# A change to a kernel

A Trainium2 kernel in raw Bass. Each change is traced through the code before it is run; then its result is given, and at the end why.

## The inputs

From the reference program:

~~~python
D_MODEL = 1024
BATCH = 1
SEQ = 256
DEPTH = 1
MEM_LEN = 256
HEAD_DIM = 64
N_HEADS = D_MODEL // HEAD_DIM
N_KV_GROUPS = 4
HEADS_PER_GROUP = N_HEADS // N_KV_GROUPS
CMP_BLOCK = 32
CMP_STRIDE = 16
SEL_BLOCK = 64
SEL_TOP_N = 16
WINDOW = 512
Q_BLOCK = 128
SEL_Q_CHUNK = 16
CONV_CH = D_MODEL
CONV_WIDTH = 31
X_HEADS = 4
X_HEAD_DIM = D_MODEL // X_HEADS
D_FF = int(math.ceil(8 * D_MODEL / 3 / 256)) * 256
REL_BUCKETS = 32
REL_MAX_DIST = 128
EPS = 1e-6
SPLIT_SIZES = (
    2 * CONV_CH,
    N_HEADS * HEAD_DIM,
    N_KV_GROUPS * HEAD_DIM,
    N_KV_GROUPS * HEAD_DIM,
    N_KV_GROUPS * HEAD_DIM,
    N_KV_GROUPS * HEAD_DIM,
    N_KV_GROUPS * HEAD_DIM,
    N_KV_GROUPS * HEAD_DIM,
    3 * N_HEADS,
    D_MODEL,
    D_MODEL,
)
N_IN = sum(SPLIT_SIZES)
SPLIT_POINTS = tuple(int(v) for v in np.cumsum(SPLIT_SIZES)[:-1])
D_MIX = D_MODEL
D_A = D_MIX // 2
D_B = D_MIX - D_A
A_GROUPS = 8
A_GROUP_DIM = D_A // A_GROUPS
CHUNK = 128
B_HEADS = 8
N_KEYS = 128
def setup_inputs(seed=0):
    out = dict(first_inputs(seed))
    for name, value in second_inputs(seed + 1).items():
        if name != "x":
            out[name + "_2"] = value
    return out
def setup_inputs(seed=0):
    import zlib
    import numpy as np
    out = dict(_drawn_inputs(seed))
    spreads = {}
    factors = {'norm_mix_g': 3.104,
     'conv_ln_g': 2.726,
     'norm_x_g': 6.649,
     'ln_v_g_2': 10.55,
     'ln_v_b_2': 9.861,
     'b_spatial_2': 10.412,
     'out_norm_a_g_2': 10.774,
     'out_norm_b_g_2': 10.305,
     'norm2_g_2': 9.936,
     'final_norm_g_2': 8.178,
     'conv_dw_b': 3.234,
     'conv_ln_b': 4.726,
     'norm_ffn_g': 4.305}
    for name, (base, spread) in spreads.items():
        noise = np.random.default_rng([zlib.crc32(name.encode()), seed]).standard_normal(out[name].shape)
        drawn = base * np.exp(spread * noise) if base else spread * noise
        out[name] = __import__('jax').numpy.asarray(drawn.astype(out[name].dtype))
    for name, factor in factors.items():
        out[name] = (out[name] * factor).astype(out[name].dtype)
    return out
~~~

## The kernel

This version passes the check below. Parts that the changes do not touch are left out, as marked.

~~~python
from contextlib import ExitStack
import math
import numpy as np
import concourse.bass as bass
from concourse import mybir
F32 = mybir.dt.float32
F32R = mybir.dt.float32r
BF16 = mybir.dt.bfloat16
U32 = mybir.dt.uint32
ALU = mybir.AluOpType
ACT = mybir.ActivationFunctionType
AX = mybir.AxisListType.X
P = 128
S = 256
TT = S // P
D = 1024
KC = D // P
RING = 4
# ... lines 19 to 21 left out
G, R, HD = 4, 4, 64
# ... lines 23 to 30 left out
NEXP = 128
EARLY = NEXP // 2
TB = 4
ACT_ROWS = 2
BLOCKS = S // TB
STAGES = [("xk", 8), ("uconv", 16), ("kc", 2), ("vc", 2), ("q", 8), ("ks", 2), ("kw", 2), ("gates", 1), ("v", 4),
          ("gattn", 8), ("gconv", 8), ("xv", 8), ("pwout", 16), ("xq", 8), ("xo", 8),
          ("ffn", 3 * FC), ("va", 4), ("q2", 4), ("k2", 4), ("ua", 4), ("v2", 4), ("wout2", 8),
          ("wq2", 2 * PH), ("expert_u", NEXP), ("expert_v", NEXP)]
# ... lines 40 to 45 left out
def build(nc, stream, xT_d, memT_d, cols_d, dw_d, onehot_d, relb_d, pos_d, w1_d, w2_d, ident_d, iota_d,
          lnv_d, rope_d, wsT_d, bs_d, lc_d, skT_d, fg_d, out_d):
    ctx = ExitStack()
    with ctx:
        def sb(name, shape, dt=F32):
            return ctx.enter_context(nc.sbuf_tensor(name, shape, dt))
        def sem(name):
            return ctx.enter_context(nc.semaphore(name))
# ... lines 54 to 60 left out
        arena = sb("arena", [P, P * S])
# ... lines 62 to 65 left out
        routeT = sb("routeT", [P, 3, S])
        hot = sb("onehots", [P, 2, TB, P])
# ... lines 68 to 83 left out
        hf = at(2048, KC, S)
        sq = at(4096, KC, S)
        cacc = at(6144, KC, S)
        qT = at(8192, KC, S)
        kcT, vcT, ksT, kwT = (at(10240 + 512 * n, 2, S) for n in range(4))
        vrows = at(12288, TT, 512)
        gcon = at(13312, KC, S)
        gatt = at(15360, KC, S)
        bias = at(17408, NH, 384)
        mem2 = at(17408, KC, S)
        w1 = at(13312, 2, CMP_BLOCK // 2, HD)
        z = [at(15360, G + 1, S), at(29936, G + 1, S)]
        kx = at(23552, KC, S)
        vx = at(25600, TT, D)
        vconv = at(27648, KC, CONV_W - 1 + S)
        prob = at(29936, 2, 800)
        dw = at(31536, KC, CONV_W)
        w2 = at(31784, 2, P)
        cmid = at(32040, 2, G * NCMP)
        posterm = at(32160, 2)
        kcmp = at(32164, 2 * NCMP)
        gates = at(32194, 3, NH, TT)
        gates_by_row = act2[0:3 * NH, 0, :]
        vcmp = at(32290, 2, P)
        mean2 = at(32546, KC, 2)
        cols = at(32568, 11, KC)
        gate = at(6144, 2, S)
        csum = at(25600, S)
        whole = [at(10240, D), at(26624, D)]
        onehot = at(6144, 512)
        relb = at(6656, NH)
        brow = at(6688, 512)
        pT = at(4096, 2, 2, 512)
        xprob = at(29936, 2, 512)
        xpT = at(4096, 2, 512)
        ua, va = at(6144, TT, 512), at(7168, TT, 512)
        q2, k2, v2 = (at(8192 + 1024 * n, TT, 512) for n in range(3))
        wsT = at(11264, 8, P)
        lnv = at(12288, 2, 512)
        rope = at(13312, TT, 2, 32)
        bs = at(13440, 8)
        stat = at(13448, 32)
        qk2T = at(13824, 2, 4, S)
        lc = at(15872, TT, S)
        mix = at(16384, 2, TT, 512)
        tmpA = at(18432, TT, 512)
        tmpB = at(19456, TT, 512)
        prob2 = at(20480, 2, 512)
        pT2 = at(21504, 8, 512)
        rinv8 = at(13480, 8, 2)
        qq = at(16384, 2 * PH, S)
        eq = at(16384, 2048).bitcast(BF16).rearrange("p (k j n) -> p k j n", k=2, j=TOPK)
        prod = at(18432, 2048).bitcast(BF16).rearrange("p (k j n) -> p k j n", k=2, j=TOPK)
        steps = at(29072, 1024).bitcast(BF16).rearrange("p (j n) -> p j n", j=TOPK)
        sc = at(20480, TT, 2 * PH, NK)
        cand = at(20480, TT * PH, TOPK, TOPK)
        rest = at(24576, 256)
        val = at(24832, TT, PH, 2, TOPK)
        idx = at(25344, TT, PH, 2, TOPK).bitcast(U32)
        idxb = at(25856, 256).bitcast(BF16).rearrange("p (t k j h) -> p t k j h", t=TT, k=2, j=TOPK)
        cval = at(26368, TT * PH, TOPK)
        cidx = at(26624, TT * PH, TOPK).bitcast(U32)
        cpart = at(26880, 2, TT * PH * TOPK).bitcast(U32)
        cpartb = at(27392, 256).bitcast(BF16).rearrange("p (t k a h) -> p t k a h", t=TT, k=2, a=TOPK)
        pick = at(27904, 3, TT, PH * TOPK)
        psm = at(28672, TT * PH)
        iota = at(28688, P)
        skT = at(28816, 2, P)
# ... lines 152 to 157 stand in the diff
        fin = at(0, TT, D)
        fsq = at(2048, TT, D)
        fg = hot[:].rearrange("p q t i -> p (q t i)")
        bank = [ctx.enter_context(nc.psum_tensor(f"bank{b}", [P, 512], F32)) for b in range(8)]
        bias_d = nc.dram_tensor("bias_rows", [NH, 512], F32, kind="Internal")
        landed = [sem(f"unit_landed{s}") for s in range(RING)]
        hi_ready = sem("hi_ready")
        first_half_hi, first_half_lo = sem("first_half_hi"), sem("first_half_lo")
        lo_ready = sem("lo_ready")
        unit_done = sem("unit_done")
        bank_free = [sem(f"bank_free{b}") for b in range(8)]
        act_seq, dve_seq, pool_seq = sem("act_seq"), sem("dve_seq"), sem("pool_seq")
        consts_in, const2_in, lnv_in = sem("consts_in"), sem("const2_in"), sem("lnv_in")
        x_in, mem2_in, mem_in = sem("x_in"), sem("mem_reloaded"), [sem("mem_first"), sem("mem_second")]
        onehot_in = sem("onehot_in")
        w1_in = sem("w1_in")
        init = sem("init")
        norm_sq = sem("norm_sq")
        col_sum = sem("col_sum")
        col_std = sem("col_std")
        rows_summed = sem("rows_summed")
        silu_done = sem("silu_done")
        ffn_prod = sem("ffn_prod")
        norm_sum = sem("norm_sum")
        norm_out = sem("norm_out")
        opnd_hi = sem("opnd_hi")
        opnd_ready = sem("opnd_ready")
        opnd_used = sem("opnd_used")
        brow_done = sem("brow_done")
        brow_sb = sem("brow_sb")
        brow_out = sem("brow_out")
        bias_in = [sem("bias_even_pairs"), sem("bias_odd_pairs")]
        z_in = [sem("kc_shifted"), sem("vc_shifted")]
        gate_sig = sem("gate_sig")
        branch_gates = sem("branch_gates")
        cmp_h = sem("cmp_h")
        cmp_o = sem("cmp_o")
        taps, first_taps = sem("taps"), sem("first_taps")
        scores = sem("scores")
        exped = sem("exped")
        scale_ready = sem("scale_ready")
        scaled = [sem("even_scaled"), sem("odd_scaled")]
        probsT = sem("probsT")
        attended = sem("attended")
        conv_sum = sem("conv_sum")
        conv_cent = sem("conv_cent")
        conv_sq = sem("conv_sq")
        csum_done = sem("csum_done")
        csum_seq = sem("csum_seq")
        y_split = sem("y_split")
        wout_bank = sem("wout_bank")
        conv_var = sem("conv_var")
        conv_ln = sem("conv_ln")
        conv_act = sem("conv_act")
        y_ready = sem("y_ready")
        xs = sem("xs")
        xs_max = sem("xs_max")
        xs_rinv = sem("xs_rinv")
        xs_scaled = sem("xs_scaled")
        xpt = sem("xpt")
        xo_done = sem("xo_done")
        xo_ready = sem("xo_ready")
        xo_bank = sem("xo_bank")
        hid_hi = sem("hid_hi")
        hid_ready = sem("hid_ready")
        stat_ready = sem("stat_ready")
        stat_std = sem("stat_std")
        ln2 = sem("ln2")
        mixed = sem("mixed")
        roped = sem("roped")
        qk_t = sem("qk_t")
        s2 = sem("s2")
        s2_exp = sem("s2_exp")
        p2t = sem("p2t")
        o2 = sem("o2")
        mix_ready = sem("mix_ready")
        mix_t = sem("mix_t")
        mix_split = sem("mix_split")
        wout2_bank = sem("wout2_bank")
        ffn_bank = sem("ffn_bank")
        sk_s = sem("sk_s")
        routed = sem("routed")
        route_t = sem("route_t")
        c_exp = sem("c_exp")
# ... lines 242 to 248 stand in the diff
        tile_half = sem("tile_half")
        late_gated = sem("late_gated")
        wall_ps = sem("wall_ps")
        ehid_hi = sem("ehid_hi")
        ehid_ready = sem("ehid_ready")
        fin_bank, fin_sq = sem("fin_bank"), sem("fin_sq")
        fin_out = sem("fin_out")
        fg_in = sem("fg_in")
        stored = sem("stored")
        U = FIRST
        (O_MEM, O_MIX, O_XV, O_CONV, O_Y, O_X, O_XO, O_FFN, O_2, O_MIX2, O_PEER, O_EXP) = range(12)
        WHOLE = [U["gattn"] + n for n in range(2, 16, 2)]
        FIRST_USE = [U[n] for n in ("xk", "uconv", "xv", "pwout", "pwout", "xq", "xo", "ffn", "va", "wout2", "wq2", "expert_u")]
        FROM_PSUM = (O_Y, O_XO, O_MIX2)
        READY = [KC * (k + 1 - sum(f < k for f in FROM_PSUM)) for k in range(12)]
        (N_MIX, N_X, N_FFN, N_2, N_PEER) = range(5)
        SQUARED = [1 + KC * (k - 1) for k in range(6)]
        RELEASED = {O_MIX: 0, O_XV: KC - 1, O_EXP: 2 * (KC - 1)}
        uses, filled, base = [0] * 8, {}, {}
        def pwout_unit(kind, n):
            return U["pwout"] + PWOUT.index((kind, n))
        def emptied(eng, name):
            b, n = filled[name]
            eng.wait_ge(bank_free[b], n)
        block = ctx.enter_context(nc.Block())
        @block.sync
        def _(sp):
            def load(u, slot, guarded):
                if guarded:
                    sp.wait_ge(lo_ready, u - RING + 1)
                src = stream[u] if isinstance(u, int) else stream[bass.ds(u, 1)].rearrange("a p n -> p (a n)")
                sp.dma_start(raw[:, slot, :], src).then_inc(landed[slot], 16)
            for half in range(2):
                c = slice(half * KC // 2, (half + 1) * KC // 2)
                sp.dma_start(hf[:, c, :], memT_d[:, c, :]).then_inc(mem_in[half], 16)
                load(half, half, False)
            for u in range(2, RING):
                load(u, u, False)
            body = (UNITS - RING) // RING
            with sp.Fori(0, body) as i:
                for s in range(RING):
                    load(i * RING + (RING + s), s, True)
            for u in range(RING * (body + 1), UNITS):
                load(u, u % RING, True)
            for t in range(TT):
                for half in range(2):
                    n0 = slice(half * 512, (half + 1) * 512)
                    sp.wait_ge(fin_out, 2 * t + half + 1)
                    sp.dma_start(out_d[t * P:(t + 1) * P, n0], fin[:, t, n0]).then_inc(stored, 16)
            sp.wait_ge(stored, 32 * TT)
        @block.tensor
        def _(pe):
            def take(b, name=None):
                if uses[b]:
                    pe.wait_ge(bank_free[b], uses[b])
                uses[b] += 1
                if name is not None:
                    filled[name] = (b, uses[b])
            def drained(*banks):
                for b in banks:
                    pe.wait_ge(bank_free[b], uses[b])
            def unit(u):
                pe.wait_ge(lo_ready, u + 1)
            def three(out, wh, wl, xh, xl, start, stop, **kw):
                pe.matmul(out, wh, xh, start=start, stop=False, **kw)
                pe.matmul(out, wh, xl, start=False, stop=False, **kw)
                return pe.matmul(out, wl, xh, start=False, stop=stop, **kw)
            def side_by_side(b, slot, c, start, stop):
# ... lines 317 to 635 left out
            def ffn_up(u, slot, b, free):
                pe.wait_ge(lo_ready, u + 1)
                if free is not None:
                    pe.wait_ge(bank_free[b], free)
# ... lines 640 to 654 left out
            def ffn_four(i, first=False):
                for k in range(4):
                    b = 4 + 2 * ((k + 1) % 2)
                    for n in range(2):
                        had = uses[b + n] + (1 if (k + 1) % 2 == 0 else 0) + k // 2
# ... lines 660 to 665 left out
            base["ffn"] = uses[4:8]
# ... lines 667 to 674 left out
            for n in range(2):
                ffn_up(u + n, (u + n) % RING, 6 + n, uses[6 + n] + f // 2)
            for b in (4, 5, 6, 7):
                uses[b] += FC // 2
# ... lines 679 to 773 left out
            mix_transposes(0)
            for h in range(5, 8):
                values2(h)
            for n in range(3):
                mix_out(n)
            mix_transposes(1)
            for n in range(3, 8):
                mix_out(n)
            def subkey_scores(hp):
                b = 6 + hp % 2
                emptied(pe, ("wq2", hp))
                take(b, ("sk", hp))
                for t in range(TT):
                    m = pe.matmul(bank[b][:, t * NK:(t + 1) * NK], qq[:, hp, t * P:(t + 1) * P], skT[:, hp % 2, :],
                                  start=True, stop=True)
                m.then_inc(sk_s, 1)
            take(4, ("wq2", 0))
            take(5, ("wq2", 1))
            project_two(U["wq2"], (4, 5), O_PEER)
            for n in range(2 * PH):
                if n >= 2:
                    project_cols(U["wq2"] + n, 4 + n % 2, ("wq2", n), last=n == 2 * PH - 1)
                if n == 1:
                    norm(N_PEER, 7)
                if n == 9:
                    pe.wait_ge(norm_out, 2 * KC)
                    take(7, ("cols", N_PEER))
                    for t in range(TT):
                        m = pe.transpose(bank[7][:, t * P:(t + 1) * P], std[:, t * P:(t + 1) * P], ident[:])
                    m.then_inc(col_sum, 1)
                if n:
                    subkey_scores(n - 1)
                if n == 2:
                    for t in range(TT):
                        for half in range(2):
                            b = 2 * t + half
                            take(b)
                            for j in range(4):
                                pe.matmul(bank[b][:, j * P:(j + 1) * P], xT[:, 4 * half + j, t * P:(t + 1) * P], ident[:],
                                          start=j == 0, stop=False, skip_group_check=True)
            def expert_up(u, slot, b, free, first=None):
                pe.wait_ge(lo_ready, u + 1)
                pe.wait_ge(bank_free[b], free)
                for c in range(KC):
                    c0 = slice(c * P, (c + 1) * P)
                    if first is not None:
                        chunk_ready(first, c)
                    m = three(bank[b][:, 0:S], w_hi[:, slot, c0], w_lo[:, slot, c0], a_hi[:, c, :], a_lo[:, c, :],
                              c == 0, c == KC - 1)
                m.then_inc(unit_done, 1)
            u0 = U["expert_u"]
            def early_four(i, first=None):
                for k in range(RING):
                    b = 4 + k % 2
                    expert_up(i * RING + (u0 + k), (u0 + k) % RING, b, i * 2 + (uses[b] + k // 2), first if k == 0 else None)
                    if first is not None and k == 0:
                        subkey_scores(2 * PH - 1)
            early_four(0, O_EXP)
            with pe.Fori(1, EARLY // RING - 1) as i:
                early_four(i)
            for t in range(TT):
                pe.wait_ge(routed, 1)
                take(6 + t, ("route", t))
                for n in range(3):
                    m = pe.transpose(bank[6 + t][:, n * P:(n + 1) * P], pick[:, n, t, :], ident[:])
                m.then_inc(route_t, 1)
            early_four(EARLY // RING - 1)
            for b in (4, 5):
# ... lines 842 to 850 stand in the diff
                for j in range(TB):
                    m = pe.matmul(bank[6 + q][:, j * NEXP:(j + 1) * NEXP], hot[:, q, j, :], row_hot[q][j],
                                  start=True, stop=True)
                m.then_inc(wall_ps, 1)
            def late_up(u, slot, b, free):
                pe.wait_ge(lo_ready, u + 1)
                pe.wait_ge(bank_free[b], free)
                for c in range(KC):
                    m = side_by_side(b, slot, c, c == 0, c == KC - 1)
# ... lines 860 to 870 stand in the diff
            base["late"] = uses[4:8]
            def down_half(slot, par, t, half, last=False):
                t0 = slice(t * P, (t + 1) * P)
                n0 = slice(half * 512, (half + 1) * 512)
                o = bank[2 * t + half][:, :]
                pe.matmul(o, h_hi[:, par, t0], w_hi[:, slot, n0], start=False, stop=False, skip_group_check=True)
                pe.matmul(o, h_hi[:, par, t0], w_lo[:, slot, n0], start=False, stop=False, skip_group_check=True)
                return pe.matmul(o, h_lo[:, par, t0], w_hi[:, slot, n0], start=False, stop=last, skip_group_check=True)
            def expert_down(u, slot, n, par):
                pe.wait_ge(lo_ready, u + 1)
                pe.wait_ge(ehid_ready, n + 1)
                for t in range(TT):
                    for half in range(2):
                        m = down_half(slot, par, t, half)
                m.then_inc(unit_done, 1)
            def last_two(u, n):
                for t in range(TT):
                    for half in range(2):
                        for k in range(2):
                            if t == 0 and half == 0:
                                pe.wait_ge(lo_ready, u + k + 1)
                                pe.wait_ge(ehid_ready, n + k + 1)
                            m = down_half((u + k) % RING, (n + k) % 2, t, half, last=k == 1)
                        m.then_inc(fin_bank, 1)
            u0 = U["expert_v"]
            with pe.Fori(0, NEXP // RING - 1) as i:
                for k in range(RING):
                    expert_down(i * RING + (u0 + k), (u0 + k) % RING, i * RING + k, k % 2)
            for n in range(NEXP - RING, NEXP - 2):
                expert_down(u0 + n, (u0 + n) % RING, n, n % 2)
            last_two(u0 + NEXP - 2, NEXP - 2)
        @block.gpsimd
        def _(pool):
            pool.wait_ge(landed[1], 16)
            pool.dma_start(xT, xT_d).then_inc(x_in, 16)
            pool.dma_start(onehot[0:32], onehot_d).then_inc(onehot_in, 16)
            pool.dma_start(relb[0:32], relb_d).then_inc(onehot_in, 16)
            pool.dma_start(cols[:, 0:10, :], cols_d).then_inc(consts_in, 16)
            pool.dma_start(ident[:], ident_d).then_inc(consts_in, 16)
            pool.dma_start(dw, dw_d).then_inc(consts_in, 16)
            pool.memset(ones[:], 1.0 / D).then_inc(init, 1)
            pool.memset(eps[:], EPS).then_inc(init, 1)
            pool.memset(vconv[:, :, 0:CONV_W - 1], 0.0).then_inc(init, 1)
            for kv in range(2):
                pool.memset(z[kv][:, G, :], 0.0).then_inc(pool_seq, 1)
            emptied(pool, "brow")
            pool.wait_ge(brow_sb, 1)
            pool.dma_start(bias_d.ap(), brow[0:NH]).then_inc(brow_out, 16)
            pool.wait_ge(brow_out, 16)
            def bias_rows(pair):
                rows = bass.AP(bias_d, 2 * pair * 512 + 1, [[1, P], [512, 2], [1, 384]])
                pool.dma_start(bias[:, 2 * pair:2 * pair + 2, :], rows).then_inc(bias_in[pair % 2], 16)
            bias_rows(0)
            pool.wait_ge(pool_seq, 2)
            pool.dma_start(w2[0:HD, 0, 0:HD], w2_d[0]).then_inc(w1_in, 16)
            pool.dma_start(w2[0:HD, 0, HD:P], w2_d[0]).then_inc(w1_in, 16)
            pool.dma_start(w2[HD:P, 1, 0:HD], w2_d[1]).then_inc(w1_in, 16)
            for kv in range(2):
                pool.dma_start(z[kv][0:HD, G, 0:CMP_BLOCK], pos_d[kv]).then_inc(w1_in, 16)
                pool.dma_start(z[kv][HD:P, G, 0:CMP_BLOCK - 1], pos_d[kv][:, 1:CMP_BLOCK]).then_inc(w1_in, 16)
            for kv, (name, src) in enumerate((("kc", kcT), ("vc", vcT))):
                for j in range(2):
                    emptied(pool, (name, j))
                for odd in range(2):
                    r = slice(odd * HD, (odd + 1) * HD)
                    pool.dma_start(z[kv][0:HD, odd:G:2, :], src[r, :, :]).then_inc(z_in[kv], 16)
                    pool.dma_start(z[kv][HD:P, odd:G:2, 0:S - 1], src[r, :, 1:S]).then_inc(z_in[kv], 16)
            bias_rows(1)
            for kv in range(2):
                pool.wait_ge(unit_done, U["uconv"] + 14 + 3 * kv)
                pool.dma_start(w1[:, kv, :, :].rearrange("p a b -> p (a b)"), w1_d[kv]).then_inc(w1_in, 16)
            for hh in range(NH):
                s = hh % 2
                if s and hh < NH - 1:
                    pool.wait_ge(scale_ready, hh + 1)
                    pool.wait_ge(exped, hh + 1)
                    for b in range(3):
                        for t in range(TT):
                            n0, n1 = [(0, P), (P, 384)][t] if b < 2 else (t * NCMP, (t + 1) * NCMP)
                            v = prob[:, s, 384 * b + n0:384 * b + n1]
                            ins = pool.tensor_scalar(v, v, rinv[:, s, 2 * b + t:2 * b + t + 1], 1.0, ALU.mult, ALU.mult)
                    ins.then_inc(scaled[s], 1)
                if hh == NH - 2:
                    for b in (1, 0):
                        emptied(pool, ("s", b, NH - 1))
                        emptied(pool, ("s", b, NH - 2))
                    pool.dma_start(mem2, memT_d).then_inc(mem2_in, 16)
                if s and hh // 2 + 2 < NH // 2:
                    bias_rows(hh // 2 + 2)
                for pair, after_head in enumerate((1, 3, 9)):
                    if hh == after_head:
                        pool.wait_ge(taps, 2 * (CONV_W - 1) * (pair + 1))
                        if pair == 0:
                            pool.tensor_tensor(csum, cacc[:, 0, :], cacc[:, 1, :], ALU.add).then_inc(csum_seq, 1)
                        else:
                            pool.wait_ge(csum_seq, 2 * pair - 1)
                            pool.tensor_tensor(csum, csum, cacc[:, 2 * pair, :], ALU.add).then_inc(csum_seq, 1)
                            pool.wait_ge(csum_seq, 2 * pair)
                            pool.tensor_tensor(csum, csum, cacc[:, 2 * pair + 1, :], ALU.add).then_inc(csum_seq, 1)
            for h in range(XH):
                pool.wait_ge(xs_rinv, h + 1)
                emptied(pool, ("xs", h))
                for t in range(TT):
                    v = xprob[:, h % 2, t * S:(t + 1) * S]
                    ins = pool.tensor_scalar(v, v, rinv[:, h % 2, t:t + 1], 1.0, ALU.mult, ALU.mult)
                ins.then_inc(xs_scaled, 1)
            pool.wait_ge(norm_sum, 3)
            for dst, src in ((wsT, wsT_d), (rope, rope_d), (bs, bs_d), (lc, lc_d), (skT, skT_d), (iota, iota_d)):
                pool.dma_start(dst, src).then_inc(const2_in, 16)
            for n in range(2):
                pool.dma_start(lnv[:, n, :], lnv_d[n:n + 1, :].to_broadcast([P, 512])).then_inc(lnv_in, 16)
# ... lines 982 to 997 stand in the diff
        def _(act):
            rounded, seq = [0], [0]
            def hi(u, slot):
                act.wait_ge(landed[slot], (u - slot) * (16 // RING) + 16)
                if not isinstance(u, int) or u >= RING:
                    act.wait_ge(unit_done, u - RING + 1)
                dst = whole[u // 2 % 2] if isinstance(u, int) and u in WHOLE else w_hi[:, slot, :]
                act.activation(dst, raw[:, slot, :], ACT.Copy).then_inc(hi_ready, 1)
            def hi_to(n):
                for u in range(rounded[0], min(n, UNITS)):
                    hi(u, u % RING)
                rounded[0] = max(rounded[0], n)
            def after(ins):
                ins.then_inc(act_seq, 1)
                seq[0] += 1
                act.wait_ge(act_seq, seq[0])
            def from_unit(u):
                hi_to(u + RING)
                act.wait_ge(unit_done, u + 1)
            def copy_cols(name, n, dst, scale=1.0, func=ACT.Copy):
                from_unit(U[name] + n)
                b, _ = filled[(name, n)]
                act.activation(dst, bank[b][:, 0:S], func, scale=scale).then_inc(bank_free[b], 1)
            def copy_rows(name, first, dst, scale=1.0, func=ACT.Copy):
                from_unit(first + 3)
                for t in range(TT):
                    b, _ = filled[(name, t)]
                    act.activation(dst[t], bank[b][:, :], func, scale=scale).then_inc(bank_free[b], 1)
            def norm(k, b=3):
                act.wait_ge(norm_sum, k + 1)
                act.activation(std[:], bank[b][:, 0:S], ACT.Sqrt, bias=eps[:, 0:1]).then_inc(bank_free[b], 1)
            def sqrt_ahead():
                act.activation(spare[:], eps[:], ACT.Sqrt)
            def squares(c):
                act.activation(sq[:, c, :], xT[:, c, :], ACT.Square).then_inc(norm_sq, 1)
            def residual_squares(name):
                for j in range(KC):
                    hi_to(U[name] + j + RING)
                    emptied(act, (name, j))
                    squares(j)
            def operand(k, source, ready):
                hi_to(FIRST_USE[k] + RING - 2)
                for c in range(KC):
                    if c < KC - 1:
                        act.wait_ge(opnd_used, RELEASED[k] + c + 1)
                    else:
                        act.wait_ge(unit_done, FIRST_USE[k])
                    ready(c)
                    act.activation(a_hi[:, c, :], source(c), ACT.Copy).then_inc(opnd_hi, 1)
                hi_to(FIRST_USE[k] + RING - 1)
            def normed_operand(k, n):
                operand(k, lambda c: hf[:, c, :], lambda c: act.wait_ge(norm_out, KC * n + c + 1))
            def row_std(v, n):
                act.wait_ge(stat_ready, n)
                act.activation(v, v, ACT.Sqrt, bias=eps[:, 0:1]).then_inc(stat_std, 1)
            for half in range(2):
                act.wait_ge(mem_in[half], 16)
                for c in range(half * KC // 2, (half + 1) * KC // 2):
                    act.activation(a_hi[:, c, :], hf[:, c, :], ACT.Copy).then_inc(opnd_hi, 1)
                if half == 0:
                    act.wait_ge(landed[0], 16)
                    act.activation(w_hi[:, 0, 0:D // 2], raw[:, 0, 0:D // 2], ACT.Copy).then_inc(first_half_hi, 1)
                    act.activation(w_hi[:, 0, D // 2:D], raw[:, 0, D // 2:D], ACT.Copy).then_inc(hi_ready, 1)
                    rounded[0] = 1
                hi_to(half + 1)
            hi_to(RING - 1)
            for j in range(8):
                if j == 7:
# ... lines 1066 to 1382 left out
            def early_gelu(i, k):
                u = u0 + k
                act.wait_ge(unit_done, i * RING + (u + 1))
                tile = wall[:, bass.ds(i * RING + k, 1), :].rearrange("p a t -> p (a t)")
# ... lines 1387 to 1399 left out
            for t in range(TT):
                act.wait_ge(route_t, t + 1)
                act.activation(minus_weight[:, t * P:(t + 1) * P], bank[6 + t][:, 256:384], ACT.Copy, scale=-1.0)
                act.activation(routeT[:, :, t * P:(t + 1) * P], bank[6 + t][:, 0:384].rearrange("p (a b) -> p a b", a=3), ACT.Copy)\
# ... lines 1404 to 1406 left out
            for q in range(2):
                emptied(act, ("route", q))
            u0 = U["expert_u"] + EARLY
            def hidden_hi(n, par):
                act.activation(h_hi[:, par, :], wall[:, bass.ds(n, 1), :].rearrange("p a t -> p (a t)"), ACT.Copy)\
                   .then_inc(ehid_hi, 1)
            def hot_distances(n):
                act.wait_ge(wall_ps, n - 1)
                for j in range(TB - ACT_ROWS, TB):
                    token = slice(n * TB + j, n * TB + j + 1)
                    ins = act.activation(row_hot[n % 2][j], iota_k[:], ACT.Abs, bias=routeT[:, 0, token], scale=-1.0)
                ins.then_inc(distances, 1)
            def hot_weights(n):
                act.wait_ge(distances, n - 1)
                for j in range(TB - ACT_ROWS, TB):
                    row, token = row_hot[n % 2][j], slice(n * TB + j, n * TB + j + 1)
                    ins = act.activation(row, row, ACT.Relu, bias=routeT[:, 2, token], scale=minus_weight[:, token])
                ins.then_inc(hot_by_act, 1)
            def late_halves(n):
                b, gated = bank[4 + n % 2], TB * (n + 1)
# ... lines 1427 to 1429 left out
                if gated < S:
                    act.activation(wall[:, EARLY + n, gated:S], b[:, S + gated:2 * S], ACT.Copy)
                act.activation(routeT[:, n % 2, 0:gated], b[:, S:S + gated], ACT.Copy).then_inc(tile_half, 1)
            def late_gelu(n):
                gated = TB * (n + 1)
                act.wait_ge(bank_free[4 + n % 2], base["early"][n % 2] + n // 2 + 1)
                if gated < S:
                    act.activation(wall[:, EARLY + n, gated:S], wall[:, EARLY + n, gated:S], ACT.Gelu_apprx_tanh)
                act.activation(routeT[:, n % 2, 0:gated], routeT[:, n % 2, 0:gated], ACT.Gelu_apprx_tanh).then_inc(tile_act, 1)
# ... lines 1439 to 1467 left out
            with act.Fori(BLOCKS // RING, NEXP // RING - 1) as i:
                for k in range(RING):
                    down(i, k)
            for n in range(NEXP - RING, NEXP - 1):
# ... lines 1472 to 1491 left out
        def _(dve):
# ... lines 1493 to 1957 left out
            after(dve.tensor_copy(iota_k[:], iota))
            def top16(x, values, places, spare):
                after(dve.max(values[:, 0:8], x))
                dve.max_index(places[:, 0:8], values[:, 0:8], x)
                after(dve.match_replace(spare, values[:, 0:8], x, -3.4e38))
                after(dve.max(values[:, 8:16], spare))
                after(dve.max_index(places[:, 8:16], values[:, 8:16], spare))
            for n in range(2 * PH * TT):
                hp, t = n // TT, n % TT
                if n == 4:
                    normed(N_PEER, G_NORM2, hf)
                if n == 2 * PH:
                    operand_rest(O_EXP, lambda c: hf[:, c, :])
                lo_to(U["wq2"] + n + RING - 1)
                emptied(dve, ("sk", hp))
                top16(sc[:, t, hp, :], val[:, t, hp // 2, hp % 2, :], idx[:, t, hp // 2, hp % 2, :], rest[:, 0:NK])
            end = U["expert_u"] + EARLY - 1
            paced = [0]
            def early_lo(k):
                paced[0] += 1
                lo_to(min(split_done[0] + (k if paced[0] % 2 else 1), end))
            for t in range(TT):
                ins = dve.tensor_copy(idxb[:, t, :, :, :], idx[:, t, :, :, :].rearrange("p h k j -> p k j h"))
            after(ins)
            early_lo(2)
            for t in range(TT):
                after(dve.tensor_tensor(cand[:, t * PH:(t + 1) * PH, :, :], val[:, t, :, 0, :].unsqueeze(3).to_broadcast([P, PH, TOPK, TOPK]),
                                        val[:, t, :, 1, :].unsqueeze(2).to_broadcast([P, PH, TOPK, TOPK]), ALU.add))
            for n in range(TT * PH):
                early_lo(2)
                top16(cand[:, n, :, :].rearrange("p a b -> p (a b)"), cval[:, n, :], cidx[:, n, :], rest)
            dve.tensor_tensor(pick[:, 2, :, :].rearrange("p t (h k) -> p (t h) k", k=TOPK), cval,
                              cval[:, :, 0:1].to_broadcast([P, TT * PH, TOPK]), ALU.subtract).then_inc(c_sub, 1)
            flat = cidx.rearrange("p a b -> p (a b)")
            dve.tensor_scalar(cpart[:, 0, :], flat, 4, None, ALU.logical_shift_right)
            after(dve.tensor_scalar(cpart[:, 1, :], flat, TOPK - 1, None, ALU.bitwise_and))
            for k in range(2):
                ins = dve.tensor_copy(cpartb[:, :, k, :, :], cpart[:, k, :].rearrange("p (t h a) -> p t a h", t=TT, h=PH))
            after(ins)
            dve.wait_ge(steps_built, 1)
            def lookups(t):
                part = cpartb[:, t, :, :, :].rearrange("p k a h -> p k (a h)")
                after(dve.tensor_tensor(eq, part.unsqueeze(2).to_broadcast([P, 2, TOPK, P]),
                                        steps.unsqueeze(1).to_broadcast([P, 2, TOPK, P]), ALU.is_equal))
                early_lo(1)
                after(dve.tensor_tensor(prod.rearrange("p k j (a h) -> p (k j) a h", h=PH), eq.rearrange("p k j (a h) -> p (k j) a h", h=PH),
                                        idxb[:, t, :, :, :].rearrange("p k j h -> p (k j) h").unsqueeze(2).to_broadcast([P, 2 * TOPK, TOPK, PH]),
                                        ALU.mult))
                early_lo(1)
                after(dve.tensor_tensor(eq[:, :, 0:8, :], prod[:, :, 0:8, :], prod[:, :, 8:16, :], ALU.add))
                after(dve.tensor_tensor(prod[:, :, 0:4, :], eq[:, :, 0:4, :], eq[:, :, 4:8, :], ALU.add))
                early_lo(1)
                after(dve.tensor_tensor(eq[:, :, 0:2, :], prod[:, :, 0:2, :], prod[:, :, 2:4, :], ALU.add))
                for k in range(2):
                    ins = dve.tensor_tensor(pick[:, k, t, :].rearrange("p (h a) -> p a h", h=PH),
                                            eq[:, k, 0, :].rearrange("p (a h) -> p a h", h=PH),
                                            eq[:, k, 1, :].rearrange("p (a h) -> p a h", h=PH), ALU.add)
                return ins
            early_lo(1)
            after(lookups(0))
            early_lo(1)
            after(lookups(1))
            early_lo(1)
            dve.wait_ge(c_exp, TT)
            w3 = pick[:, 2, :, :].rearrange("p t (h k) -> p (t h) k", k=TOPK)
            after(dve.tensor_reduce(psm, w3, AX, ALU.add))
            after(dve.reciprocal(psm, psm))
            for t in range(TT):
                w3 = pick[:, 2, t, :].rearrange("p (h k) -> p h k", k=TOPK)
                ins = dve.tensor_tensor(w3, w3, psm[:, t * PH:(t + 1) * PH].unsqueeze(2).to_broadcast([P, PH, TOPK]), ALU.mult)
            ins.then_inc(routed, 1)
# ... lines 2029 to 2034 stand in the diff
                    dve.wait_ge(wall_ps, n - 1)
                for j in range(TB - ACT_ROWS if n >= 2 else TB):
                    token = slice(n * TB + j, n * TB + j + 1)
                    ins = dve.tensor_scalar(row_hot[q][j], iota_k[:], routeT[:, 0, token], routeT[:, 2, token], ALU.is_equal, ALU.mult)
                ins.then_inc(hot_ready, 1)
            def gate_block(n):
                q, done, tokens = n % 2, EARLY + n, slice(n * TB, (n + 1) * TB)
                dve.wait_ge(wall_ps, n + 1)
                w = bank[6 + q][:, :].rearrange("p (t i) -> p i t", t=TB)
                v = wall[:, 0:done, tokens]
                dve.tensor_tensor(v, w[:, 0:done, :], v, ALU.mult)
                dve.tensor_copy(wall[:, done:NEXP, tokens], w[:, done:NEXP, :]).then_inc(bank_free[6 + q], 1)
            def sum_tile(n):
                b, gated = bank[4 + n % 2], TB * (n + 1)
                dve.wait_ge(tile_half, n + 1)
                if gated < S:
                    v = wall[:, EARLY + n, gated:S]
                    dve.tensor_tensor(v, b[:, gated:S], v, ALU.add)
                v = routeT[:, n % 2, 0:gated]
                dve.tensor_tensor(v, b[:, 0:gated], v, ALU.add).then_inc(bank_free[4 + n % 2], 1)
            def gate_tile(n):
                q, gated = n % 2, TB * (n + 1)
                dve.wait_ge(tile_act, n + 1)
                dve.wait_ge(bank_free[6 + q], base["blocks"][q] + n // 2 + 1)
                v = wall[:, EARLY + n, 0:gated]
                dve.tensor_tensor(v, routeT[:, q, 0:gated], v, ALU.mult).then_inc(late_gated, 1)
            def hidden_lo(n, par):
                dve.wait_ge(ehid_hi, n + 1)
                dve.tensor_tensor(h_lo[:, par, :], wall[:, bass.ds(n, 1), :].rearrange("p a t -> p (a t)"),
                                  h_hi[:, par, :].bitcast(F32), ALU.subtract).then_inc(ehid_ready, 1)
            build_hots(0)
            lo_to(U["expert_u"] + EARLY + RING - 1)
            for q in range(2):
                dve.wait_ge(bank_free[4 + q], base["early"][q])
            u0 = U["expert_u"] + EARLY
            for n in range(BLOCKS):
                if n + 1 < BLOCKS:
                    build_hots(n + 1)
                if n:
                    sum_tile(n - 1)
                lo(u0 + n + 3, (u0 + n + 3) % RING)
                if n:
                    gate_tile(n - 1)
                gate_block(n)
            for q in range(2):
                dve.wait_ge(bank_free[6 + q], base["late"][2 + q])
            hidden_lo(0, 0)
            sum_tile(BLOCKS - 1)
            gate_tile(BLOCKS - 1)
            u0 = U["expert_v"]
            dve.wait_ge(late_gated, BLOCKS)
            with dve.Fori(0, NEXP // RING - 1) as i:
                for k in range(RING):
                    hidden_lo(i * RING + (k + 1), (k + 1) % 2)
                    lo(i * RING + (u0 + k + 3), (u0 + k + 3) % RING)
            for n in range(NEXP - RING, NEXP - 1):
                hidden_lo(n + 1, (n + 1) % 2)
                if u0 + n + 3 < UNITS:
                    lo(u0 + n + 3, (u0 + n + 3) % RING)
            dve.wait_ge(fg_in, 16)
            for t in range(TT):
                dve.wait_ge(fin_sq, t + 1)
                dve.tensor_tensor(rinv[:, 0, t:t + 1], sums[:, t, 0:1], sums[:, t, 1:2], ALU.add).then_inc(stat_ready, 1)
                dve.wait_ge(stat_std, 4 + t)
                after(dve.reciprocal(rinv[:, 0, t:t + 1], rinv[:, 0, t:t + 1]))
                for half in range(2):
                    n0 = slice(half * 512, (half + 1) * 512)
                    dve.scalar_tensor_tensor(fin[:, t, n0], bank[2 * t + half][:, :], rinv[:, 0, t:t + 1], fg[:, n0], ALU.mult, ALU.mult)\
# ... lines 2103 to 2115 left out
def kernel(**inputs):
# ... lines 2117 to 2136 left out
    eu = a["expert_u_2"][0].reshape(NEXP, P, KC, P).transpose(0, 3, 2, 1).reshape(NEXP, P, D)
    ev = a["expert_v_2"][0].reshape(NEXP, P, D)
# ... lines 2139 to 2177 left out
~~~

## The check

Each version is built for the chip and then run in the instruction-level simulator with its race detector on. The run must end, and the outputs must be finite and agree with the reference within bounds. A version can fail by a data race, a semaphore race, a deadlock, NaN or inf, wrong values, a read of memory that it has not written, or a refusal by the build. The simulator fills memory that was never written with NaN and refuses most reads of bytes that still belong to an earlier tile.

## Change 1, to the kernel above

~~~diff
--- before.py
+++ after.py
@@ -152,6 +152,7 @@
         iota_k = sb("iota_k", [P, P])
         wall = at(0, P, S)
         minus_weight = wall[:, NEXP - 1, :]
+        row_of = wall[:, NEXP - 2, :].bitcast(U32)
         act_hot = act2[:].rearrange("p a (b i) -> p (a b) i", i=NEXP)
         std_hot = std[:].rearrange("p (b i) -> p b i", i=NEXP)
         row_hot = [[act_hot[:, j, :] for j in range(TB)], [std_hot[:, 0, :], std_hot[:, 1, :], ident[:], ones[:]]]
@@ -242,7 +243,8 @@
         c_sub = sem("c_sub")
         steps_built = sem("steps_built")
         tile_act = sem("tile_act")
-        hot_built = sem("hot_built")
+        hot_fetched = [sem("even_hots_fetched"), sem("odd_hots_fetched")]
+        rows_named = sem("rows_named")
         hot_ready = sem("hot_ready")
         hot_by_act = sem("hot_by_act")
         distances = sem("distances")
@@ -842,9 +844,9 @@
                 uses[b] += EARLY // 2
             base["early"] = uses[4:6]
             base["blocks"] = uses[6:8]
-            def weight_block(n, q, free, by_act):
+            def weight_block(n, q, free, by_act, fetched):
                 pe.wait_ge(hot_ready, n + 1)
-                pe.wait_ge(hot_built, n + 1)
+                pe.wait_ge(hot_fetched[q], fetched)
                 if by_act:
                     pe.wait_ge(hot_by_act, n - 1)
                 pe.wait_ge(bank_free[6 + q], free)
@@ -860,11 +862,12 @@
                 m.then_inc(unit_done, 1)
             u0 = U["expert_u"] + EARLY
             for k in range(RING):
-                weight_block(k, k % 2, uses[6 + k % 2] + k // 2, k >= 2)
+                weight_block(k, k % 2, uses[6 + k % 2] + k // 2, k >= 2, 16 * TB * (k // 2 + 1))
                 late_up(u0 + k, (u0 + k) % RING, 4 + k % 2, uses[4 + k % 2] + k // 2)
             with pe.Fori(1, BLOCKS // RING) as i:
                 for k in range(RING):
-                    weight_block(i * RING + k, k % 2, i * 2 + (uses[6 + k % 2] + k // 2), True)
+                    weight_block(i * RING + k, k % 2, i * 2 + (uses[6 + k % 2] + k // 2), True,
+                                 i * (RING // 2 * 16 * TB) + 16 * TB * (k // 2 + 1))
                     late_up(i * RING + (u0 + k), (u0 + k) % RING, 4 + k % 2, i * 2 + (uses[4 + k % 2] + k // 2))
             for b in (4, 5, 6, 7):
                 uses[b] += BLOCKS // 2
@@ -982,16 +985,15 @@
             pool.wait_ge(const2_in, 96)
             pool.wait_ge(col_sum, 2)
             pool.tensor_copy(steps, iota[:, 0:TOPK].unsqueeze(2).to_broadcast([P, TOPK, P])).then_inc(steps_built, 1)
-            for t in range(TT):
-                emptied(pool, ("route", t))
+            pool.wait_ge(rows_named, 1)
             for n in range(BLOCKS):
                 q = n % 2
                 if n >= 2:
                     pool.wait_ge(wall_ps, n - 1)
                 for j in range(TB):
                     token = slice(n * TB + j, n * TB + j + 1)
-                    ins = pool.tensor_scalar(hot[:, q, j, :], iota_k[:], routeT[:, 1, token], None, ALU.is_equal)
-                ins.then_inc(hot_built, 1)
+                    pool.indirect_dma_start(hot[:, q, j, :], None, ident_d, bass.IndirectOffsetOnAxis(row_of[:, token], 0))\
+                        .then_inc(hot_fetched[q], 16)
             pool.wait_ge(wall_ps, BLOCKS)
             pool.dma_start(fg, fg_d.to_broadcast([P, D])).then_inc(fg_in, 16)
         @block.scalar
@@ -2029,6 +2031,7 @@
             lo_to(U["expert_u"] + EARLY - 1)
             for t in range(TT):
                 emptied(dve, ("route", t))
+            dve.tensor_copy(row_of[:], routeT[:, 1, :]).then_inc(rows_named, 1)
             def build_hots(n):
                 q = n % 2
                 if n >= 2:
~~~

### Trace

1. The diff, hunk by hunk.
- Hunk 1 adds `row_of`, a U32 view of `wall[:, NEXP - 2, :]`: tile 126 of `wall`, arena floats 32256 to 32511.
- Hunk 2 drops `hot_built`, and adds the pair `hot_fetched` and the semaphore `rows_named`.
- Hunk 3 makes `weight_block` wait on `hot_fetched[q]`.
- Hunk 4 passes the counts for that wait, static and in the loop.
- Hunk 5 removes the Pool waits for `("route", t)`, adds `rows_named`, and replaces four `is_equal` ops on `routeT[:, 1, token]` by four gathers of `ident_d` rows into `hot[:, q, j, :]`.
- Hunk 6 adds a DVE copy `routeT[:, 1, :]` to `row_of`.

2. Do the gathers give the same values? The old `hot` row had 1.0 where `iota_k` equals the index in that partition. Row r of the identity has 1.0 at column r. `ident_d` is the DRAM source of `ident`, so the later reuse of SBUF `ident` in `row_hot` leaves it alone. The index is `row_of[:, token]`, one U32 per partition for each of 128 partitions. The DVE copy converts whole-number floats 0 to 127, exact in fp32, so the values agree.

3. Are the operands legal? Indirect DMA from Pool is the software path, which the Trainium skill's DMA page names as its place. Source is DRAM, destination and offsets are SBUF, and no PSUM is touched. `idx` and `cidx` are already U32 views of the arena. Nothing here asks for a refusal.

4. Semaphore counts. Four gathers of 16 give 64 per block. Blocks 0 and 2 wait on the even semaphore for `16*4*(0+1)=64` and `16*4*2=128`. In the loop, i=1, k=0 is block 4: `1*128+64=192`, the third even block. A middle trip, i=8, k=3 is block 35: `1024+128=1152`, the 18th odd block, 18*64=1152. The last, i=15, k=3 is block 63: `1920+128=2048=32*64`. All match.

5. Can a partial count from a later block satisfy a wait, as the DMA page warns? Block n+2 on the same semaphore issues only after `pool.wait_ge(wall_ps, n+1)`, which needs block n+1's matmuls, queued after the PE wait for block n's full count. At most one block's four DMAs are in flight on one semaphore, and the wait takes all 64. This closes.

6. Are the `hot` slots reused safely? Pool at n waits `wall_ps >= n-1`; block n-2's matmuls produce that count and are the last readers of slot q. The `fg` load waits for `BLOCKS`. Closed.

7. The removed Pool waits. DVE still has `emptied(dve, ("route", t))` for both t before the copy, and Pool waits for the copy's increment. `routeT[:, 1, :]` is therefore written before it is read, and `row_of` is written before its first gather. The `iota_k` read by Pool disappears. A later ACT write to `routeT[:, 1, 0:8]` in `late_halves(1)` follows unit output from PE, which has passed the fetched wait of block 1, downstream of the copy. No loss there.

8. Is tile 126 free when DVE fills it? Its floats 32256 to 32511 earlier held the tail of `cmid` and `vcmp`, attention scratch of the first layer. The second-layer views printed below tile 126 stop at about 30096 (`steps`), and `mean2` and `cols` start above it, at 32546 and 32568. Early tiles 0 to 63 end at float 16383. `minus_weight` is tile 127, disjoint.

9. Who overwrites tile 126 while gathers still need it? First writer: `gate_block(n)` copies into `wall[:, done:NEXP, tokens]`, which includes tile 126 at tokens 4n to 4n+3. It waits for `wall_ps >= n+1`, thus for block n's matmuls, thus for block n's fetches, which have read those offsets. Block 0 overwrites columns 0:4, block 31 overwrites 124:128, block 63 overwrites 252:256, each after its own gathers. Closed for this writer.

10. Second writer: ACT in `late_halves(n)`, `act.activation(wall[:, EARLY + n, gated:S], ...)` under `if gated < S`, with `gated = TB*(n+1)`. Tiles 64 to 125 belong to n=0 to 61 and miss `row_of`. For n=62 the tile is 126 and `gated` is 252, less than 256, so ACT writes `wall[:, 126, 252:256]`. For n=63 the tile is 127 and `gated` is 256, so nothing lands in `minus_weight`. That is why tile 127 was a safe place, and tile 126 differs.

11. What reads `row_of[:, 252:256]`? The four gathers of block 63 (tokens 252 to 255). Does anything hold `late_halves(62)` behind them? Its input is bank 4, filled by `late_up(62)`. PE order is `weight_block(62)`, `late_up(62)`, `weight_block(63)`. Only `weight_block(63)` waits for `hot_fetched[1] >= 2048`. Completion of `late_up(62)` proves only the fetches through block 62, where the even count reaches 2048.

12. Does Pool reach the gathers before anyhow? Pool's block 63 waits for `wall_ps >= 62`, block 61's matmuls. It is issued some time after that, and nothing from it reaches ACT except through `weight_block(63)`. The DMA reads its offsets after issue, with its own completion count; that count is not waited for by ACT in any printed line. Time usually separates the two, but order does not.

13. Could ACT be held by another semaphore? `hot_distances(63)` waits `wall_ps >= 62`, `hot_weights(63)` waits `distances`, and the gating of tile 61 by DVE rests on `wall_ps` up to 62 or 63 blocks, again short of block 63's matmuls. Requiring block 63's `wall_ps` (64) before the halves of tile 62 is not printed. Lines 1427 to 1429 and the ACT loop at 1439 to 1467 are left out; the printed waits give no edge. `late_gelu(62)` also rewrites the same four columns, after DVE's `sum_tile(62)`, which itself runs before `gate_block(63)`; DVE's `sum_tile(62)` read-modify-writes `wall[:, 126, 252:256]` too, with `tile_half` as its only wait.

14. That last point strengthens the finding: on DVE at n=63 the order is `build_hots(64)` skipped, `sum_tile(62)`, `gate_tile(62)`, `gate_block(63)`. The only wait on block 63, `wall_ps >= 64`, comes after the write. So a fully printed writer touches the last offsets unordered with the gathers, save for anything hidden before `tile_half`.

15. Weighing. Counts, slots, operands and initial contents hold. The fault is the last four columns of tile 126, overwritten by ACT and then DVE for tile 62 while block 63's gathers may still read them as indices. If the write came first, the indices would be float bit patterns out of range, but the unordered pair itself is expected to be reported first, as a data race.

Verdict before the run: it fails with a data race (chance of passing: 14 in 100).

### Result

The version failed with a data race.

~~~text
RaceCondition: Single-core race (core 0)
WRITE(arena) without proper synchronization with prior op READ(arena) that updates odd_hots_fetched to 2000, but this WRITE only waited on odd_hots_fetched >= 1984.
Prior Instruction I-6951 :  PL DMACopy out=[dt.float32@onehots_set+512:[[1024, 128], [1, 128]]] in=[dt.float32@in_ident_set:[[128, 128], [1, 128]], dt.uint32@arena_set+32508:[[32768, 128], [1, 1]], R[Pool_last_index_6949]] queue=qPoolDynamic mode=Copy oob_is_err=True cce_op=AluOpType.bypass single_packet=False ant_dge_precooked=False  update:S[odd_hots_fetched]+=16
Current Instruction I-9581 : ACT Activation wait:S[late_gated]>=61 out=[dt.float32@arena_set+32508:[[32768, 128], [1, 4]]] in=[dt.float32@bank4_set+508:[[512, 128], [1, 4]], 0, 1, 0] func=ActivationFunctionType.Copy 
~~~

## Trying a fix

Steps 10 to 12 found it. Offset 32508 is `row_of[:, 252]`; 2000 is block 63's first gather, 1984 block 61's total. Block 63's indices must outlive `late_halves(62)`. `routeT[:, 1, :]` supplies that: odd `late_halves(n)` reaches only tokens of blocks up to n, already fetched.

~~~diff
--- before.py
+++ after.py
@@ -153,5 +153,5 @@
         wall = at(0, P, S)
         minus_weight = wall[:, NEXP - 1, :]
-        row_of = wall[:, NEXP - 2, :].bitcast(U32)
+        row_of = routeT[:, 1, :].bitcast(U32)
         act_hot = act2[:].rearrange("p a (b i) -> p (a b) i", i=NEXP)
         std_hot = std[:].rearrange("p (b i) -> p b i", i=NEXP)
~~~

The DVE copy now converts plane 1 in place, element onto element, and the gathers remain its only printed readers. Its first later writer, `late_halves(1)`, follows `weight_block(1)`; at n=63 `gated` is 256, but all fetches are then counted. No count or space total changes. The risks are a float reader of plane 1 in a left-out line, or a second fault after block 63 that the first one hid; both look small. Chance of passing: 90 in 100.

The patched version passed the check.

The run confirms that the gathers stay race-free with offsets in plane 1; the patched version was not run on a chip. The patch cures the fault, adds no wait and gives up nothing of the change. Another place to mend is `late_halves`, where ACT could wait for block 63's fetches. The forecast's "only printed readers" is false: `late_gelu(n)`, `sum_tile(n)` and `gate_tile(n)` read plane 1 for odd n.

## Why change 1 failed

The offsets of an indirect DMA must stay until its full completion count, which the Trainium skill's DMA page gives as the order an author has. Before the change Pool compared `routeT[:, 1, token]` itself, and `weight_block(n)` waited for `hot_built` ahead of `late_up(n)`, so ACT's writes to plane 1 came later. With the offsets in tile 126, `late_halves(62)` writes tokens 252 to 255 once `late_up(62)` is done, and PE issues that before the `weight_block(63)` that waits for block 63's gathers. A chip could gather with overwritten indices; how often is not run.

The trace in hindsight. Steps 10 and 11 decided it.
Step 5 is false: `wall_ps >= n+1`, "which needs block n+1's matmuls"; count n+1 needs blocks 0 to n only. Its conclusion holds, since block n's matmuls already follow that block's fetches.
Step 8 is false: "the tail of `cmid`"; `cmid` ends by 32160, and floats 32256 to 32511 held the tail of `gates` (to 32289) and part of `vcmp`.
Step 9 is false at n = 63: "which includes tile 126"; there `done` is 127, so the copy misses tile 126, and the multiply into `wall[:, 0:done, tokens]` overwrites 252:256, behind the same `wall_ps` wait, so the conclusion holds.
Step 13 is loose at "62 or 63 blocks"; `gate_tile(61)` needs `gate_block(61)`, thus `wall_ps` 62.
Step 13 left lines 1427 to 1429 and 1439 to 1467 open; the message settles that they give ACT's write no edge to block 63's gathers. The writes to tile 126 in steps 13 and 14 do not touch the patched version's offsets; there `late_gelu(n)` and `sum_tile(n)` write `routeT[:, 1, 0:gated]` only for odd n, after `late_halves(n)`.

To carry over. When DMA offsets are parked in a buffer that is progressively overwritten, check every writer, down to the last tiles: compare the columns it touches with the gather blocks that are proved complete before it. A neighbouring tile may be safe only because its write is skipped by a bound such as `gated < S`.
